# A change to a kernel

A Trainium2 kernel in raw Bass. Each change is traced through the code before it is run; then its result is given, and at the end why.

## The inputs

From the reference program:

~~~python
D_MODEL = 1024
BATCH = 1
SEQ = 256
DEPTH = 2
DEC_BATCH = 8
DEC_SEQ = 1
PAST_LEN = 2048
PAGE_SIZE = 128
N_A_LAYERS = DEPTH // 2
N_B_LAYERS = DEPTH - N_A_LAYERS
ML_HEADS = 4
ML_DK = 128
ML_DV = 256
ML_CHUNK = 128
ML_IN_W = 2 * ML_HEADS * ML_DK + 2 * ML_HEADS * ML_DV + 2 * ML_HEADS
ML_FORGET_BIAS = 3.0
M_INIT = -1e30
MLA_HEADS = 8
NOPE_DIM = 128
ROPE_DIM = 64
V_DIM = 128
Q_LORA = 384
KV_LORA = 256
ROPE_THETA = 10000.0
Q_BLOCK = 128
N_EXPERTS = 64
TOP_K = 8
N_GROUPS = 8
TOPK_GROUPS = 4
EXPERT_FF = 256
SHARED_FF = 256
ROUTED_SCALE = 2.5
EXPERT_BLOCK = 128
NORM_EPS = 1e-6
kernel_name = 'yoco_mlstm_mla_moe_adaln_step'
~~~

The reference program's inputs, by name, type and shape:

~~~text
x_prompt: float32 [1, 256, 1024]
x_sample: float32 [8, 1, 1024]
state_mlstm_C: float32 [1, 8, 4, 128, 256]
state_mlstm_n: float32 [1, 8, 4, 128]
state_mlstm_m: float32 [1, 8, 4]
cache_latent: float32 [160, 128, 256]
cache_krope: float32 [160, 128, 64]
page_table: int32 [8, 16]
c_prompt: float32 [1, 1024]
c_sample: float32 [8, 1024]
w_ada: float32 [2, 1024, 6144]
b_ada: float32 [2, 6144]
g_mix: float32 [2, 1024]
g_ffn: float32 [2, 1024]
w_mlstm_in: float32 [1, 1024, 3080]
b_mlstm_gates: float32 [1, 8]
g_mlstm_head: float32 [1, 1024]
w_mlstm_out: float32 [1, 1024, 1024]
w_ada_kv: float32 [1024, 2048]
b_ada_kv: float32 [2048]
g_kv_in: float32 [1024]
w_dkv: float32 [1024, 320]
g_kv_lat: float32 [256]
w_uk: float32 [256, 8, 128]
w_uv: float32 [256, 8, 128]
w_dq: float32 [1, 1024, 384]
g_q_lat: float32 [1, 384]
w_uq: float32 [1, 384, 1536]
w_mla_out: float32 [1, 1024, 1024]
w_router: float32 [2, 1024, 64]
b_router: float32 [2, 64]
w_exp_gate: float32 [2, 64, 1024, 256]
w_exp_up: float32 [2, 64, 1024, 256]
w_exp_down: float32 [2, 64, 256, 1024]
w_sh_gate: float32 [2, 1024, 256]
w_sh_up: float32 [2, 1024, 256]
w_sh_down: float32 [2, 256, 1024]
g_final: float32 [1024]
~~~

## The kernel

This version passes the check below. Parts that the changes do not touch are left out, as marked.

~~~python
from contextlib import ExitStack
import numpy as np
import concourse.bass as bass
from concourse import mybir
ALU = mybir.AluOpType
ACT = mybir.ActivationFunctionType
F32 = mybir.dt.float32
I32 = mybir.dt.int32
AX_X = mybir.AxisListType.X
P = 128
D = 1024
KC = D // P
TP = 256
TS = 8
T = TP + TS
TPAD = 3 * P
H = 4
DK, DV = 128, 256
L = 128
VA = DV + 1
AH = 8
NOPE, ROPE, VD = 128, 64, 128
QL, CL = 384, 256
PAGES, PAGE = 16, 128
E = 64
# ... lines 26 to 32 left out
RING = 6
TILE = 2048
# ... lines 35 to 44 left out
C_EPS = C_VALID + 3
# ... lines 46 to 52 stand in the diff
    c[:, C_ID:C_ID + P] = np.eye(P)
# ... lines 54 to 71 left out
    c[:, C_EPS] = EPS
# ... lines 73 to 78 stand in the diff
        self.eng, self.sem, self.base, self.n = eng, sem, base, 0
    def step(self, ins):
        self.n += 1
        ins.then_inc(self.sem, 1)
        self.eng.wait_ge(self.sem, self.base + self.n)
# ... lines 84 to 86 left out
def rep(ap, axis, n):
    a = ap.unsqueeze(axis)
    shape = list(a.shape)
    shape[axis] = n
    return a.to_broadcast(shape)
def decoder_step(nc, a, outs):
    (y_p, y_s, o_pC, o_pn, o_pm, o_plat, o_pkr, o_sC, o_sn, o_sm, o_slat, o_skr) = outs
    ctx = ExitStack()
    with ctx:
        def sb(name, shape, dt=F32):
            return ctx.enter_context(nc.sbuf_tensor(name, shape, dt))
# ... lines 98 to 104 stand in the diff
        sems = {}
        def ev(name):
            if name not in sems:
                sems[name] = ctx.enter_context(nc.semaphore("s_" + name))
            return sems[name]
# ... lines 110 to 112 left out
        ps = ctx.enter_context(nc.psum_tensor("ps", [P, 8, 512], F32))
        ring = sb("ring", [P, RING, TILE])
        cst = sb("cst", [P, NCONST])
        xT = sb("xT", [P, KC, T])
        hT = sb("hT", [P, KC, TPAD])
        xn = sb("xn", [P, KC, T])
        rs = sb("rs", [P, 4, T])
# ... lines 120 to 126 stand in the diff
        small = sb("small", [P, 512])
        niter = sb("niter", [1, 2], I32)
        blk_e = sb("blk_e", [1, 2, E], I32)
# ... lines 130 to 136 stand in the diff
        one_col = cst[:, C_ONES:C_ONES + 1]
        B_MIX, B_FFN, B_KV, B_FIN, B_HEAD, B_LAT, B_QL = 0, 16, 32, 40, 48, 56, 58
        def carve():
            at = [0]
            def take(*shape, parts=P, dt=F32):
# ... lines 142 to 148 stand in the diff
                    names = "abcd"[:len(shape)]
                    v = v.rearrange(f"p ({' '.join(names)}) -> p {' '.join(names)}",
                                    **{k: s for k, s in zip(names, shape)})
                return v
            return take
# ... lines 154 to 160 stand in the diff
        projT = take(24, T)
# ... lines 162 to 177 left out
        row_wi = take(L + 24, parts=H)
# ... lines 179 to 185 stand in the diff
        v_row = rows_s[:, 2 * H * DK:2 * H * DK + H * DV]
        def tile_k(w, c0, n):
            return w.rearrange("(k p) n -> p k n", p=P)[:, :, c0:c0 + n]
# ... lines 189 to 203 stand in the diff
        sgs = take(2, T)
        rt = take(12, 3, E)
# ... lines 206 to 233 left out
        take = carve()
# ... lines 235 to 276 left out
        def pair_slots(l, j, u):
            s = (first_slot[l] + 3 * u) % RING
            return (ring if j == 0 else ring_b)[:, s:s + 3, :]
# ... lines 280 to 298 stand in the diff
                down = a["w_exp_down"][l].rearrange("e (p k) n -> e p (k n)", p=P)
                def one(w, e):
                    return w[e] if isinstance(e, int) else w[bass.ds(e, 1)].rearrange("e p m -> p (e m)")
                def pair_tiles(j, es, wait):
                    for u in range(2):
                        v = pair_slots(l, j, u)
                        for x, w in enumerate((gate, up)):
                            wait("gu", j, u, x)
                            sp.dma_start(v[:, x, :], one(w, es[u])
                                         ).then_inc(ev(f"gu_in{l}_{j}"), 16)
                    for u in range(2):
                        wait("dn", j, u, 2)
                        sp.dma_start(pair_slots(l, j, u)[:, 2, :], one(down, es[u])
                                     ).then_inc(ev(f"dn_in{l}_{j}"), 16)
                def steady(i):
                    def wait(what, j, u, x):
                        if u == 0 and x in (0, 2):
                            sp.wait_ge(ev(f"{what}{l}"), i * 2 + j)
# ... lines 317 to 322 left out
                sp.wait_ge(ev("table"), 2 * l + 2)
# ... lines 324 to 330 left out
            def first_a(what, j, u, x):
                if j == 0:
                    sp.wait_ge(ev("usedA"), N_A - RING + 3 * u + x + 1)
                elif what == "gu" and u == 0 and x == 0:
                    sp.wait_ge(ev("x_out"), KC)
                    sp.wait_ge(ev("stored"), 64)
            n0 = experts(0, first_a)
            for q, (src, k, cols) in enumerate(tiles_b):
                s = (B_SLOT + q) % RING
                if q < RING:
                    sp.wait_ge(ev("dn0" if s % 3 == 2 else "gu0"), n0 * 2)
                else:
                    sp.wait_ge(ev("usedB"), q - RING + 1)
                sp.dma_start(slot(s, k, cols), src).then_inc(ev(f"loadedB{s}"), 16)
            def first_b(what, j, u, x):
                if j == 0:
                    sp.wait_ge(ev("usedB"), N_B - RING + 3 * u + x + 1)
                elif what == "gu" and u == 0 and x == 0:
                    sp.wait_ge(ev("x1_out"), KC)
                    sp.wait_ge(ev("stored1"), 64)
            experts(1, first_b)
        @block.scalar
        def _(act):
            A = nc.scalar
# ... lines 355 to 363 stand in the diff
            for l in range(2):
                load(rowB[B_MIX + 8 * l:B_MIX + 8 * l + 8, :], a["g_mix"][l].rearrange("(r n) -> r n", n=P), "in_cols")
# ... lines 366 to 369 left out
            load(rowB[B_LAT:B_LAT + 2, :], a["g_kv_lat"].rearrange("(r n) -> r n", n=P), "in_cols")
            load(rowB[B_QL:B_QL + 3, :], a["g_q_lat"][0].rearrange("(r n) -> r n", n=P), "in_cols")
# ... lines 372 to 382 stand in the diff
                    chain.mark(A.activation(rs[:, r, 0:cols], ps[:, bank + r, 0:cols], ACT.Ln, bias=eps_col,
                                            scale=1.0 / width))
# ... lines 385 to 387 left out
            act.wait_ge(ev("in_cst"), 16)
            norm_root("mix0", 2, D, 1)
            act.wait_ge(ev("rows_used"), 1)
            with nc.allow_non_contiguous_dma(reason="a few numbers"):
                load(wg, w_in[:, 3072:3080].rearrange("(k p) n -> p k n", p=P), "in_ml")
                load(small[0:H, 0:2], a["b_mlstm_gates"][0].rearrange("(c h) -> h c", h=H), "in_ml")
# ... lines 394 to 422 stand in the diff
                                 ).then_inc(ev("row_exps"), 1)
                    A.activation(row_wi[:, L:L + 24], rowsS[:, 10:13, :], ACT.Exp).then_inc(ev("row_exps"), 1)
            for h in range(H):
# ... lines 426 to 433 stand in the diff
                act.wait_ge(ev("logits"), l + 1)
                A.activation(rt[:, 0].rearrange("p t e -> p (t e)"), ps[:, 0, 0:3 * E], ACT.Exp, scale=-1.0
# ... lines 436 to 450 left out
                act.sem_inc(ev(f"y_stored{l}_0"), 16)
                act.sem_inc(ev(f"y_stored{l}_1"), 16)
                act.sem_inc(ev(f"y_out{l}"), 1)
                with act.Fori(0, n) as i:
                    for j in range(2):
# ... lines 456 to 458 left out
                        A.activation(hbT[:, j, :], ps[:, 6, 0:2 * P], ACT.Copy).then_inc(ev(f"hbT{l}"), 1)
                        act.wait_ge(ev(f"dn{l}"), i * 2 + (j + 2))
                        act.wait_ge(ev(f"y_stored{l}_{j}"), i * 16 + 16)
                        A.activation(yb[:, j, :], ps[:, 4:6, :].rearrange("p a n -> p (a n)"),
                                     ACT.Copy).then_inc(ev(f"y_out{l}"), 1)
                        act.wait_ge(ev(f"y_out{l}"), i * 2 + (j + 2))
                        act.dma_start(y_slots[bass.ds(i * (2 * P) + j * P, P), :], yb[:, j, :]
                                      ).then_inc(ev(f"y_stored{l}_{j}"), 16)
# ... lines 467 to 502 left out
            def cache_out(b, g):
                act.wait_ge(ev("c_turned"), b * 12 + (g + 1))
                dst = latcT[:, g // 4, (g % 4) * 512:(g % 4 + 1) * 512] if g < 8 else krcT[:, (g - 8) * 512:(g - 7) * 512]
                src = ps[:, g % 4, :] if g < 8 else ps[0:ROPE, g % 4, :]
                A.activation(dst, src, ACT.Copy).then_inc(ev("c_out_a"), 1)
            def seq_act(b, more):
# ... lines 509 to 511 left out
                A.activation(pss, pss, ACT.Exp).then_inc(ev("s_exp"), 1)
# ... lines 513 to 521 left out
            for h in range(AH):
# ... lines 523 to 526 left out
                A.activation(hT[:, h, 0:T], ps[:, h % 2, 0:T], ACT.Copy).then_inc(ev("o_T"), 1)
# ... lines 528 to 530 left out
            for t in range(3):
                n_t = P if t < 2 else TS
                act.wait_ge(ev("y_ps"), t + 1)
                A.activation(h_row[0:n_t, t, :], ps[0:n_t, 3 + 2 * (t % 2):5 + 2 * (t % 2), :].rearrange("p a n -> p (a n)"),
                             ACT.Copy).then_inc(ev("y_row"), 1)
                act.wait_ge(ev("y_row"), t + 1)
                dst = y_p[0, t * P:(t + 1) * P, :] if t < 2 else y_s.rearrange("b s d -> (b s) d")
                act.dma_start(dst, h_row[0:n_t, t, :]).then_inc(ev("y_done"), 16)
            act.wait_ge(ev("y_done"), 48)
        @block.tensor
        def _(pe):
            def mm(out, lhsT, rhs, start=True, stop=True):
                return nc.tensor.matmul(out, lhsT, rhs, start=start, stop=stop)
            def tr(out, in_, parts=P):
# ... lines 545 to 557 stand in the diff
                    ins = tr(ps[:, 2 + 2 * t + c // 4, (c % 4) * P:(c % 4 + 1) * P], x_rows[:, t, c * P:(c + 1) * P])
            for c in range(KC):
                ins = tr(ps[:, 6, 8 * c:8 * c + 8], x_rows[0:TS, 2, c * P:(c + 1) * P], TS)
            ins.then_inc(ev("turned"), 1)
            def norm_sum(tag, bank, src, groups=1):
                pe.wait_ge(ev("norm_sq"), NORM[tag])
                n = KC // groups
                for g in range(groups):
# ... lines 566 to 605 stand in the diff
                    for j in range(2):
                        if m >= 2:
                            pe.wait_ge(ev(free), m - 1)
                        for k in range(KC):
                            ins = mm(ps[:, m % 2, 0:T], w[:, k, j * P:(j + 1) * P], rhs[:, k, 0:T],
# ... lines 611 to 617 stand in the diff
                for k in range(KC):
# ... lines 619 to 636 stand in the diff
                    pe.wait_ge(ev("head_vector"), 6 * h - 4)
                    pe.wait_ge(ev("head_scalar"), 3 * h - 1)
                    pe.wait_ge(ev("head_scalar"), 3 * h)
                else:
                    pe.wait_ge(ev("row_exps"), 2)
                sel = cst[0:H, C_SEL + h * P:C_SEL + (h + 1) * P]
                mm(ps[:, 0, 0:4 * L], sel, gr[:, 8:10, :])
                mm(ps[:, 1, 0:L + 24], sel, row_wi)
                for t in range(2):
# ... lines 646 to 657 stand in the diff
                        o = ps[:, 5, (2 * j + t) * L:(2 * j + t + 1) * L]
# ... lines 659 to 662 left out
                    ins = mm(o, ones, smat[:, t, :], True, t == 0)
                    if t:
# ... lines 665 to 671 stand in the diff
                tr(ps[0:TS, 0, h * P:(h + 1) * P], smp[:, 2, h * TS:(h + 1) * TS])
            for c in range(8):
                ins = tr(ps[0:TS, 1 + c // 4, (c % 4) * P:(c % 4 + 1) * P], projT[:, 8 + c, TP:T])
# ... lines 675 to 685 stand in the diff
                for h in range(H):
                    if n >= 2:
                        pe.wait_ge(ev("s_cnew"), n - 1)
# ... lines 689 to 694 stand in the diff
            tr(ps[0:H, 6, 0:P], small[:, 16:20]).then_inc(ev("seq_ps"), 1)
            norm_sum("head", 0, xn, H)
            pe.wait_ge(ev("vec_done"), VEC["mix_h"])
            projections("A", 4, hh, "x_out")
            norm_sum("ffn0", 2, xn)
            def moe_pe(l, ph):
                pe.wait_ge(ev("h_ready"), H_READY[f"ffn{l}"])
                pe.wait_ge(ev("in_router"), 64)
# ... lines 703 to 713 left out
                for g in range(2):
# ... lines 715 to 719 left out
                    ins.then_inc(ev("used" + ph), 1)
# ... lines 721 to 732 left out
                mm(ps[0:1, 7, 137:138], over[:, 0:1], ones[0:E, 0:1]).then_inc(ev("route_ps"), 1)
# ... lines 734 to 837 left out
            for h in range(AH):
                if h % 3 == 0:
                    w = next_tile(3, 576 if h < 6 else 384)
                c0 = (h % 3) * (NOPE + ROPE)
# ... lines 842 to 975 left out
            pe.wait_ge(ev("vec_done"), VEC["y_T"])
# ... lines 977 to 984 left out
        def _(dve):
# ... lines 986 to 1000 stand in the diff
                    V.tensor_copy(xT[:, 4 * g:4 * g + 4, t * P:(t + 1) * P],
                                  ps[:, 2 + 2 * t + g, :].rearrange("p (c n) -> p c n", n=P)
                                  ).then_inc(ev("cols_out"), 1)
            V.tensor_copy(xT[:, :, TP:T], ps[:, 6, 0:64].rearrange("p (c n) -> p c n", n=TS)).then_inc(ev("cols_out"), 1)
# ... lines 1005 to 1011 stand in the diff
                dve.wait_ge(ev("norm_rs"), NORM[tag])
                step(V.tensor_tensor(xn[:, :, :], xT[:, :, :], rep(rs[:, 0, :], 1, KC), ALU.mult))
# ... lines 1014 to 1022 left out
# ... lines 1023 to 1037 stand in the diff
            step(V.tensor_scalar(gr[:, 0, 0:TP], ps[0:H, 4, 0:TP], small[0:H, 0:1], None, ALU.add))
# ... lines 1039 to 1043 left out
            V.scalar_tensor_tensor(out=gr[:, 1, 0:TP], in0=gr[:, 4, 0:TP], scalar=-1.0, in1=gr[:, 4, 0:TP],
                                   op0=ALU.mult, op1=ALU.max).then_inc(ev("vec_done"), 1)
# ... lines 1046 to 1053 left out
            def scan_rows(op, at):
                s = 1
                while s < L:
                    step(V.tensor_tensor(scan[:, :, 1 - at, 64:192], scan[:, :, at, 64:192],
                                         scan[:, :, at, 64 - s:192 - s], op))
                    at, s = 1 - at, 2 * s
                return at
            at = scan_rows(ALU.add, 0)
# ... lines 1062 to 1067 left out
            V.tensor_tensor(u_rows, i_rows, b_rows, ALU.subtract).then_inc(ev("vec_done"), 1)
            dve.wait_ge(ev("vec_done"), VEC["rows_u"])
# ... lines 1070 to 1072 left out
            at = scan_rows(ALU.max, 0)
# ... lines 1074 to 1081 left out
            step(V.tensor_tensor(rowsS[:, 8, :], rowsS[:, 7, :], rowsS[:, 1, :], ALU.max))
# ... lines 1083 to 1088 stand in the diff
            nT = smp[:, 5, :]
# ... lines 1090 to 1096 stand in the diff
                    t, c = (g - 2) // 2, 2 * (g % 2)
                    V.tensor_copy(v_tok[:, t, c:c + 2, 0:DV], bank.rearrange("p (h n) -> p h n", n=DV)
                                  ).then_inc(ev("kv_tok"), 1)
            dve.wait_ge(ev("kv_tok"), 6)
            tri = cst[:, C_TRIU:C_TRIU + P]
            for h in range(H):
                dve.wait_ge(ev("head_tensor"), 3 * h + 1)
                if h:
                    dve.wait_ge(ev("head_tensor"), 3 * h)
                ch.mark(V.tensor_scalar(wmat[:, 0, :], ps[:, 0, 0:L], small[:, 4 + h:5 + h], 0.0,
# ... lines 1107 to 1110 left out
                V.tensor_tensor(qw, projT[:, h, L:2 * L], ps[:, 1, 0:L], ALU.mult).then_inc(ev("head_vector"), 1)
# ... lines 1112 to 1119 left out
                V.tensor_scalar(nb, ones, c1[:, DV:VA], None, ALU.mult).then_inc(ev("head_vector"), 1)
# ... lines 1121 to 1123 left out
                V.tensor_copy(small[:, 16 + h:17 + h], mem[:, DV:VA]).then_inc(ev("head_vector"), 1)
# ... lines 1125 to 1128 left out
                step(V.tensor_tensor(mlx, mlx, enm, ALU.max))
# ... lines 1130 to 1135 stand in the diff
            sc_ = lambda r: smp[:, r, :].rearrange("p (h b) -> p h b", h=H)
# ... lines 1137 to 1146 left out
            dve.wait_ge(ev("seq_ps"), 2)
# ... lines 1148 to 1151 left out
            for b in range(TS):
# ... lines 1153 to 1156 left out
                for h in range(H):
                    dve.wait_ge(ev("s_outer"), n + 1)
                    c = c_half[:, (b % 4) * H + h, :]
# ... lines 1160 to 1167 stand in the diff
            step(V.tensor_scalar(sc_(8), sc_(7), -1.0, None, ALU.mult))
# ... lines 1169 to 1175 stand in the diff
                step(V.tensor_tensor(sc_(12 + j), sc_(12 + j), sc_(10 + j), ALU.add))
                step(V.tensor_tensor(hh.rearrange("p (h j) n -> p h j n", j=2)[:, :, j, TP:T], sc_(12 + j), sc_(8), ALU.mult))
            dve.wait_ge(ev("seq_ps"), 3)
            V.tensor_copy(nrow[0:H * TS, :], ps[0:H * TS, 5, 0:P]).then_inc(ev("n_rows"), 1)
            dve.wait_ge(ev("seq_ps"), 4)
            V.tensor_copy(small[0:H, 32:32 + P], ps[0:H, 6, 0:P]).then_inc(ev("n_rows"), 1)
            dve.wait_ge(ev("head_vector"), 6 * H)
            dve.wait_ge(ev("mem_stored"), 16 * H)
            square("head", xn[:, :, :], hh)
            og = projT[:, 16:24, :]
# ... lines 1186 to 1196 left out
            ins.then_inc(ev("vec_done"), 1)
            def add_gated(ph, half0, used0, gate, free):
                for m in range(KC):
                    dve.wait_ge(ev(("used" if m % 2 else "half") + ph), (used0 if m % 2 else half0) + m // 2 + 1)
                    o = ps[:, m % 2, :]
                    ch.mark(V.scalar_tensor_tensor(out=xT[:, m, 0:TP], in0=o[:, 0:TP], scalar=modT[:, gate + m, 0:1],
                                                   in1=xT[:, m, 0:TP], op0=ALU.mult, op1=ALU.add))
                    V.tensor_tensor(small[:, 200 + m * 8:208 + m * 8], o[:, TP:T], modT[:, gate + m, 1:9], ALU.mult
                                    ).then_inc(ev(free), 1)
# ... lines 1206 to 1212 stand in the diff
                ch.mark(V.memset(hT[:, :, T:TPAD], 0.0))
# ... lines 1214 to 1336 left out
                for t in range(3):
                    dve.wait_ge(ev("accT"), 3 * l + t + 1)
                    if t < 2:
                        cols = slice(t * P, (t + 1) * P)
# ... lines 1341 to 1358 left out
            V.tensor_copy(cidx, ptf).then_inc(ev("vec_done"), 1)
# ... lines 1360 to 1372 left out
            V.tensor_copy(krr, ps[0:ROPE, 4, 0:T]).then_inc(ev("vec_done"), 1)
# ... lines 1374 to 1384 left out
            V.tensor_tensor(krT[:, 0:T], krT[:, 0:T], krr, ALU.add).then_inc(ev("vec_done"), 1)
# ... lines 1386 to 1406 left out
            V.tensor_tensor(qrope, qrope, hkv[0:ROPE], ALU.add).then_inc(ev("vec_done"), 1)
            caus = cst[:, C_CAUS:C_CAUS + P]
            for n in range(8):
                t, nk, u = n // 4, P * (n // 4 + 1), n % 2
                dve.wait_ge(ev("p_scores"), n + 1)
                bank = ps[:, u, :].rearrange("p (j k) -> p j k", j=2)
# ... lines 1413 to 1427 left out
            def cache_out(b, g):
                dve.wait_ge(ev("c_turned"), b * 12 + (g + 1))
                dst = latcT[:, g // 4, (g % 4) * 512:(g % 4 + 1) * 512] if g < 8 else krcT[:, (g - 8) * 512:(g - 7) * 512]
                src = ps[:, g % 4, :] if g < 8 else ps[0:ROPE, g % 4, :]
                V.tensor_copy(dst, src).then_inc(ev("c_out_d"), 1)
            SEQ_STEPS = 5
            def seq_dve(b, more):
# ... lines 1435 to 1451 left out
                V.tensor_tensor(pss.rearrange("p (t h) -> p t h", h=AH), pss.rearrange("p (t h) -> p t h", h=AH),
                                rep(ps[:, 5, 128:136], 1, PAGES + 1), ALU.subtract).then_inc(ev("seq_vector"), 1)
# ... lines 1454 to 1486 left out
            ins.then_inc(ev("vec_done"), 1)
        @block.gpsimd
# ... lines 1489 to 1494 stand in the diff
            for v in range(2):
                pool.dma_start(y_slots[E * SLOTS:, v * 512:(v + 1) * 512].rearrange("(r p) n -> p r n", p=P),
                               rep(zero_row[:, :], 1, MAXOVER * SLOTS // P)).then_inc(ev("y_zero"), 16)
# ... lines 1498 to 1511 left out
            pool.wait_ge(ev("n_rows"), 1)
            store(o_sn[0].rearrange("b h k -> (b h) k"), nrow[0:H * TS, :], "stored")
            pool.wait_ge(ev("n_rows"), 2)
            store(o_pn[0, 0], small[0:H, 32:32 + P], "stored")
            def moe_pool(l):
# ... lines 1517 to 1527 left out
                def gather(u, b, count):
                    nc.gpsimd.tensor_copy(gidx[:, u:u + 1], idx_all[:, bass.ds(b, 1)]).then_inc(ev(f"gidx{l}"), 1)
# ... lines 1530 to 1606 left out
~~~

## The check

Each version is built for the chip and then run in the instruction-level simulator with its race detector on. The run must end, and the outputs must be finite and agree with the reference within bounds. A version can fail by a data race, a semaphore race, a deadlock, NaN or inf, wrong values, a read of memory that it has not written, or a refusal by the build. The simulator fills memory that was never written with NaN and refuses most reads of bytes that still belong to an earlier tile.

## Change 1, to the kernel above

~~~diff
--- before.py
+++ after.py
@@ -46,7 +46,8 @@
 C_SELF = C_EPS + 1
 C_PMOD = C_SELF + 8
 C_TOK = C_PMOD + 1
-NCONST = C_TOK + 3
+C_ROWS = C_TOK + 3
+NCONST = C_ROWS + 36
 def constants():
     c = np.zeros((P, NCONST), np.float32)
     i = np.arange(P)
@@ -73,6 +74,9 @@
     c[:, C_SELF:C_SELF + 8] = np.where(np.eye(P, 8) > 0, 0.0, NEG)
     c[:, C_PMOD] = i % 8
     c[:, C_TOK:C_TOK + 3] = i[:, None] + P * np.arange(3)[None, :]
+    for g in range(4):
+        for n in range(9):
+            c[32 * g + n, C_ROWS + 9 * g + n] = 1.0
     return c
 class Chain:
     def __init__(self, eng, sem, base=0):
@@ -98,7 +102,7 @@
         NORM = {tag: n + 1 for n, tag in enumerate(("mix0", "head", "ffn0", "mix1", "lat", "ql", "ffn1", "fin"))}
         H_READY = {tag: n + 1 for n, tag in enumerate(("mix0", "ffn0", "kv", "mix1", "ffn1"))}
         VEC = {tag: n + 1 for n, tag in enumerate((
-            "cs_rows", "zeros", "modkv", "gate_abs", "rows_u", "rows_m", "mix_h",
+            "cs_rows", "zeros", "gate_abs", "rows_u", "rows_m", "mix_h",
             "cache_idx", "kr_raw", "lat_T", "kr_T", "ql_T", "q_rope", "y_T"))}
         PES = {tag: n + 1 for n, tag in enumerate((
             "gates", "nT_ps", "u_ps", "kr_rot", "lat_tok_ps"))}
@@ -120,7 +124,7 @@
         modT = sb("modT", [P, NMOD, 9])
         colA = sb("colA", [P, 112])
         colB = sb("colB", [P, 61])
-        csT = sb("csT", [P, KC, 9])
+        csT = sb("csT", [P, KC, 32])
         amod = sb("amod", [P, KC, 9])
         wrt = sb("wrt", [P, 2, KC, E])
         brt = sb("brt", [P, 2, E])
@@ -130,7 +134,7 @@
         tok_i = sb("tok_i", [P, 3], I32)
         zero_i = sb("zero_i", [P, NPAIR], I32)
         zero_row = sb("zero_row", [P, 512])
-        arena = sb("arena", [P, 26900])
+        arena = sb("arena", [P, 26800])
         ident = cst[:, C_ID:C_ID + P]
         ones = cst[:, C_ONES:C_ONES + P]
         eps_col = cst[:, C_EPS:C_EPS + 1]
@@ -142,7 +146,7 @@
                 n = int(np.prod(shape))
                 v = arena[0:parts, at[0]:at[0] + n]
                 at[0] += n
-                assert at[0] <= 26900, at[0]
+                assert at[0] <= 26800, at[0]
                 if dt is not F32:
                     v = v.bitcast(dt)
                 if len(shape) > 1:
@@ -154,7 +158,7 @@
         take = carve()
         x_rows = take(3, D)
         c_rows = take(D)
-        c_sig = take(D)
+        c_exp = take(72)
         rowA = take(P)
         rowB = take(P)
         take = carve()
@@ -179,7 +183,7 @@
         smp = take(24, H * TS)
         bcs = take(H, 24)
         nrow = take(P)
-        mod_rows = arena[0:9, 0:6 * D]
+        mod_rows = take(2, 512)
         rows_s = hT[0:TS].rearrange("p c n -> p (c n)")
         k_one = rows_s[:, 0:H * DK]
         k_row = rows_s[:, H * DK:2 * H * DK]
@@ -189,15 +193,24 @@
         def slot(s, k, n):
             return ring[:, s, 0:k * n].rearrange("p (k n) -> p k n", k=k)
         w_in, w_out = a["w_mlstm_in"][0], a["w_mlstm_out"][0]
-        NADA = 24
-        straight_a = [(tile_k(a["w_ada_kv"], i * 256, 256), KC, 256) for i in range(8)]
-        straight_a += [(tile_k(w_in, i * 256, 256), KC, 256) for i in range(12)]
-        straight_a += [(tile_k(w_out, i * 256, 256), KC, 256) for i in range(4)]
+        ADA = [(a["w_ada"][r // 3], r % 3) if r < 6 else (a["w_ada_kv"], 0) for r in range(7)]
+        ada_tiles = [(w[k * P:(k + 1) * P, c * 2048:(c + 1) * 2048], 1, 2048) for w, c in ADA for k in range(KC)]
+        in_tiles = [(tile_k(w_in, i * 256, 256), KC, 256) for i in range(12)]
+        out_tiles = [(tile_k(w_out, i * 256, 256), KC, 256) for i in range(4)]
         def shared_tiles(l):
             return [(tile_k(a["w_sh_gate"][l], 0, FF), KC, FF), (tile_k(a["w_sh_up"][l], 0, FF), KC, FF),
                     (a["w_sh_down"][l].rearrange("(k p) n -> p k n", p=P), 2, D)]
-        straight_a += shared_tiles(0)
-        N_A = 2 * NADA + len(straight_a)
+        straight_a = ada_tiles[0:KC]
+        for i in range(12):
+            straight_a += [in_tiles[i]] + ada_tiles[KC + 2 * i:KC + 2 * i + 2]
+        straight_a += ada_tiles[KC + 24:]
+        IN_AT = [KC + 3 * i for i in range(12)]
+        OUT_AT = len(straight_a)
+        straight_a += out_tiles + shared_tiles(0)
+        N_A = len(straight_a)
+        def ada_at(r, k):
+            n = KC * r + k
+            return n if n < KC else n + 1 + (n - KC) // 2 if n < KC + 24 else n + 12
         take = carve()
         shT = take(KC, T)
         hs = take(2, T)
@@ -280,19 +293,11 @@
         block = ctx.enter_context(nc.Block())
         @block.sync
         def _(sp):
-            w_ada = [a["w_ada"][l].rearrange("(k p) n -> p k n", p=P) for l in range(2)]
-            for s in range(RING):
-                sp.dma_start(slot(s, KC, 256), w_ada[0][:, :, s * 256:(s + 1) * 256]
-                             ).then_inc(ev(f"loadedA{s}"), 16)
-            for l in range(2):
-                with sp.Fori(1 - l, NADA // RING) as i:
-                    for s in range(RING):
-                        sp.wait_ge(ev("usedA"), i * RING + (l * NADA - RING + s + 1))
-                        sp.dma_start(slot(s, KC, 256), w_ada[l][:, :, bass.ds(i * (RING * 256) + s * 256, 256)]
-                                     ).then_inc(ev(f"loadedA{s}"), 16)
-            for n, (src, k, cols) in enumerate(straight_a):
-                sp.wait_ge(ev("usedA"), 2 * NADA - RING + n + 1)
-                sp.dma_start(slot(n % RING, k, cols), src).then_inc(ev(f"loadedA{n % RING}"), 16)
+            for q, (src, k, cols) in enumerate(straight_a):
+                if q >= RING:
+                    sp.wait_ge(ev("usedA"), q - RING + 1)
+                dst = slot(q % RING, k, cols) if k > 1 else ring[:, q % RING, :]
+                sp.dma_start(dst, src).then_inc(ev(f"loadedA{q % RING}"), 16)
             def experts(l, first):
                 gate = a["w_exp_gate"][l].rearrange("e (p k) n -> e p (k n)", p=P)
                 up = a["w_exp_up"][l].rearrange("e (p k) n -> e p (k n)", p=P)
@@ -355,9 +360,9 @@
             chain = Chain(act, ev("act_steps"))
             def load(dst, src, what):
                 act.dma_start(dst, src).then_inc(ev(what), 16)
-            load(cst[:, :], a["consts"], "in_cst")
             load(c_rows[0:1, :], a["c_prompt"], "in_c")
             load(c_rows[1:9, :], a["c_sample"], "in_c")
+            load(cst[:, :], a["consts"], "in_cst")
             for l in range(2):
                 load(rowA[48 * l:48 * l + 48, :], a["b_ada"][l].rearrange("(r n) -> r n", n=P), "in_cols")
             load(rowA[96:112, :], a["b_ada_kv"].rearrange("(r n) -> r n", n=P), "in_cols")
@@ -372,11 +377,13 @@
             for t in range(2):
                 load(x_rows[:, t, :], a["x_prompt"][0, t * P:(t + 1) * P, :], "in_x")
             load(x_rows[0:TS, 2, :], a["x_sample"].rearrange("b s d -> (b s) d"), "in_x")
-            for l in range(2):
-                load(wrt[:, l], a["w_router"][l].rearrange("(k p) n -> p k n", p=P), "in_router")
-                load(brt[:, l], a["b_router"][l:l + 1, :].to_broadcast([P, E]), "in_router")
-            act.wait_ge(ev("in_c"), 32)
-            A.activation(c_sig[0:9, :], c_rows[0:9, :], ACT.Exp, scale=-1.0).then_inc(ev("c_exp"), 1)
+            act.wait_ge(ev("turned"), 1)
+            A.activation(c_exp, ps[:, 0, 0:72], ACT.Exp, scale=-1.0).then_inc(ev("c_exp"), 1)
+            def turn_out(r):
+                act.wait_ge(ev("usedA"), ada_at(r, KC - 1) + 1)
+                if r >= 2:
+                    act.wait_ge(ev("mod_turned"), r - 1)
+                A.activation(mod_rows[:, r % 2, :], ps[:, 7, :], ACT.Copy).then_inc(ev("mod_row"), 1)
             def norm_root(tag, bank, width, n, reps=1, cols=T):
                 act.wait_ge(ev("norm_sum"), NORM[tag])
                 for r in range(reps):
@@ -394,29 +401,18 @@
                 load(rowsS[:, 0, :], a["state_mlstm_m"][0].rearrange("b h -> h b"), "in_ml")
             load(nrow[0:H * TS, :], a["state_mlstm_n"][0].rearrange("b h k -> (b h) k"), "in_ml")
             load(c_half, a["state_mlstm_C"][0, 0:4].rearrange("b h k v -> k (b h) v"), "in_c0")
-            act.sem_inc(ev("mod_row"), 2)
-            for l in range(2):
-                if l:
-                    act.wait_ge(ev("mod_turned"), l)
-                with act.Fori(0, NADA // RING) as i:
-                    for s in range(RING):
-                        act.wait_ge(ev("usedA"), i * RING + (l * NADA + s + 1))
-                        A.activation(mod_rows[:, bass.ds(i * (RING * 256) + s * 256, 256)], ps[0:9, 4 + s % 2, 0:256],
-                                     ACT.Copy).then_inc(ev("mod_row"), 1)
-            act.wait_ge(ev("mod_turned"), 2)
-            for q in range(8):
-                act.wait_ge(ev("usedA"), 2 * NADA + q + 1)
-                A.activation(mod_rows[:, q * 256:(q + 1) * 256], ps[0:9, 4 + q % 2, 0:256], ACT.Copy
-                             ).then_inc(ev("mod_row"), 1)
+            turn_out(0)
             act.wait_ge(ev("vec_done"), VEC["gate_abs"])
             chain.step(A.activation(gr[:, 2, 0:TP], gr[:, 1, 0:TP], ACT.Exp, scale=-1.0))
             chain.mark(A.activation(rowsS[:, 3, :], rowsS[:, 2, :], ACT.Exp, scale=-1.0))
             chain.step(A.activation(gr[:, 3, 0:TP], gr[:, 2, 0:TP], ACT.Ln, bias=one_col[0:H]))
             A.activation(rowsS[:, 4, :], rowsS[:, 3, :], ACT.Ln, bias=one_col[0:H]).then_inc(ev("gate_ln"), 1)
             for m in range(24):
-                act.wait_ge(ev("usedA" if m % 2 else "halfA"), (2 * NADA + 8 if m % 2 else 0) + m // 2 + 1)
+                act.wait_ge(ev("usedA" if m % 2 else "halfA"), (IN_AT[m // 2] if m % 2 else m // 2) + 1)
                 fn, scale = (ACT.Exp, -1.0) if m >= 16 else (ACT.Copy, DK ** -0.5 if 4 <= m < 8 else 1.0)
                 A.activation(projT[:, m, :], ps[:, m % 2, 0:T], fn, scale=scale).then_inc(ev("proj_out"), 1)
+                if m % 8 == 7:
+                    turn_out(m // 8 + 1)
                 if m == 11:
                     act.wait_ge(ev("vec_done"), VEC["rows_m"])
                     A.activation(row_wi[:, 0:L], gr[:, 8, L:2 * L], ACT.Exp, bias=small[0:H, 2:3], scale=-1.0
@@ -426,8 +422,12 @@
                 act.wait_ge(ev("head_vector"), 6 * h + 1)
                 A.activation(wmat, wmat, ACT.Exp, scale=-1.0).then_inc(ev("head_scalar"), 1)
                 A.activation(enm, ps[:, 0, 2 * L:4 * L], ACT.Exp, scale=-1.0).then_inc(ev("head_scalar"), 1)
+                if h == 2:
+                    turn_out(4)
                 act.wait_ge(ev("head_vector"), 6 * h + 2)
                 A.activation(bcs[:, h, :], ps[:, 1, L:L + 24], ACT.Copy).then_inc(ev("head_scalar"), 1)
+            turn_out(5)
+            turn_out(6)
             norm_root("head", 0, DV, 1, reps=4)
             norm_root("ffn0", 2, D, 1)
             def moe_act(l):
@@ -545,13 +545,13 @@
                 return nc.tensor.matmul(out, in_, ident[0:parts, 0:parts], start=True, stop=True,
                                         is_transpose=True)
             pe.wait_ge(ev("in_cst"), 16)
+            pe.wait_ge(ev("in_c"), 32)
+            for c in range(KC):
+                ins = tr(ps[:, 0, 9 * c:9 * c + 9], c_rows[0:9, c * P:(c + 1) * P], 9)
+            ins.then_inc(ev("turned"), 1)
             pe.wait_ge(ev("in_cols"), 12 * 16)
             tr(ps[:, 1, 0:112], rowA[0:112, :], 112)
             tr(ps[:, 1, 112:173], rowB[0:61, :], 61).then_inc(ev("turned"), 1)
-            pe.wait_ge(ev("vec_done"), VEC["cs_rows"])
-            for c in range(KC):
-                ins = tr(ps[:, 0, 9 * c:9 * c + 9], c_sig[0:9, c * P:(c + 1) * P], 9)
-            ins.then_inc(ev("turned"), 1)
             pe.wait_ge(ev("in_x"), 48)
             for t in range(2):
                 for c in range(KC):
@@ -566,40 +566,47 @@
                     for c in range(n):
                         ins = mm(ps[:, bank + g, 0:T], ones, src[:, g * n + c, 0:T], c == 0, c == n - 1)
                 ins.then_inc(ev("norm_sum"), 1)
-            pe.wait_ge(ev("cols_out"), 8)
-            norm_sum("mix0", 2, xn)
-            def ada_product(w, bank):
-                for k in range(KC):
-                    ins = mm(ps[0:9, bank, 0:256], csT[:, k, :], w[:, k, :], k == 0, k == KC - 1)
-                ins.then_inc(ev("usedA"), 1)
-            def turn_mod(l, bank, chunks):
-                pe.wait_ge(ev("mod_row"), 2 + NADA * l + chunks // 2)
-                for m in range(chunks):
-                    ins = tr(ps[:, bank, 9 * m:9 * m + 9], mod_rows[:, m * P:(m + 1) * P], 9)
-                ins.then_inc(ev("mod_turned"), 1)
-            for l in range(2):
-                with pe.Fori(0, NADA // RING) as i:
-                    for s in range(RING):
-                        pe.wait_ge(ev("mod_row"), i * RING + (l * NADA + s + 1))
-                        pe.wait_ge(ev(f"loadedA{s}"), i * 16 + (16 + l * 16 * (NADA // RING)))
-                        ada_product(slot(s, KC, 256), 4 + s % 2)
-                turn_mod(l, 6 + l, 48)
             at = [0]
             def next_tile(k, n):
                 q = at[0]
                 at[0] += 1
-                if q < len(straight_a):
-                    pe.wait_ge(ev(f"loadedA{q % RING}"), 16 * (2 * NADA // RING + q // RING + 1))
+                if q < N_A:
+                    pe.wait_ge(ev(f"loadedA{q % RING}"), 16 * (q // RING + 1))
                     return slot(q % RING, k, n)
-                q -= N_A - 2 * NADA
+                q -= N_A
                 s = (B_SLOT + q) % RING
                 pe.wait_ge(ev(f"loadedB{s}"), 16 * (q // RING + 1))
                 return slot(s, k, n)
-            for q in range(8):
-                pe.wait_ge(ev("mod_row"), 2 * NADA + q + 1)
-                ada_product(next_tile(KC, 256), 4 + q % 2)
-            turn_mod(2, 0, 16)
-            def projections(ph, tiles, rhs, free):
+            def turn_mod(r):
+                pe.wait_ge(ev("mod_row"), r + 1)
+                if r:
+                    pe.wait_ge(ev("mod_in"), r)
+                for q in range(4):
+                    ins = mm(ps[:, 3, 300 + 36 * q:336 + 36 * q], mod_rows[:, r % 2, q * P:(q + 1) * P],
+                             cst[:, C_ROWS:C_ROWS + 36])
+                ins.then_inc(ev("mod_turned"), 1)
+            ada_next = [0]
+            def ada(tiles):
+                for _ in range(tiles):
+                    r, k = divmod(ada_next[0], KC)
+                    ada_next[0] += 1
+                    assert at[0] == ada_at(r, k)
+                    if r >= 2 and k == 2:
+                        turn_mod(r - 1)
+                    w = next_tile(1, 2048)
+                    if r and k == 0:
+                        pe.wait_ge(ev("mod_row"), r)
+                    for g in range(4):
+                        ins = mm(ps[32 * g:32 * g + 32, 7, :], csT[:, k, :], w[:, 0, g * 512:(g + 1) * 512],
+                                 k == 0, k == KC - 1)
+                    ins.then_inc(ev("usedA"), 1)
+            pe.wait_ge(ev("vec_done"), VEC["cs_rows"])
+            ada(4)
+            pe.wait_ge(ev("cols_out"), 7)
+            norm_sum("mix0", 2, xn)
+            ada(4)
+            turn_mod(0)
+            def projections(ph, tiles, rhs, free, between=0):
                 m = 0
                 for q in range(tiles):
                     w = next_tile(KC, 256)
@@ -611,7 +618,7 @@
                                      k == 0, k == KC - 1)
                         ins.then_inc(ev(("used" if j else "half") + ph), 1)
                         m += 1
-            pe.wait_ge(ev("vec_done"), VEC["modkv"])
+                    ada(between)
             pe.wait_ge(ev("h_ready"), H_READY["mix0"])
             pe.wait_ge(ev("in_ml"), 64)
             for g in range(2):
@@ -619,18 +626,18 @@
                     ins = mm(ps[0:H, 4 + g, 0:T], wg[:, k, 4 * g:4 * g + 4], hT[:, k, 0:T], k == 0, k == KC - 1)
             ins.then_inc(ev("pe_done"), 1)
             tr(ps[:, 2, 300:332], nrow[0:H * TS, :], H * TS).then_inc(ev("pe_done"), 1)
-            projections("A", 12, hT, "proj_out")
+            projections("A", 12, hT, "proj_out", between=2)
             pe.wait_ge(ev("proj_out"), 24)
             pe.wait_ge(ev("vec_done"), VEC["rows_u"])
             for t in range(2):
                 ins = tr(ps[:, 3, 4 * t:4 * t + 4], gr[:, 5, t * L:(t + 1) * L], H)
             ins.then_inc(ev("pe_done"), 1)
             for g in range(6):
-                if g >= 4:
-                    pe.wait_ge(ev("kv_tok"), g - 3)
+                if g >= 3:
+                    pe.wait_ge(ev("kv_tok"), g - 2)
                 t, c0 = (g, 4) if g < 2 else ((g - 2) // 2, 8 + 4 * (g % 2))
                 for c in range(4):
-                    ins = tr(ps[:, 4 + g % 4, c * P:(c + 1) * P], projT[:, c0 + c, t * L:(t + 1) * L])
+                    ins = tr(ps[:, 4 + g % 3, c * P:(c + 1) * P], projT[:, c0 + c, t * L:(t + 1) * L])
                 ins.then_inc(ev("kv_tok_ps"), 1)
             for h in range(H):
                 if h:
@@ -646,12 +653,14 @@
                     ins = mm(ps[:, 2, t * L:(t + 1) * L], projT[:, 4 + h, t * L:(t + 1) * L],
                              projT[:, h, t * L:(t + 1) * L])
                 ins.then_inc(ev("head_tensor"), 1)
+                ada(2)
                 pe.wait_ge(ev("head_vector"), 6 * h + 3)
                 if not h:
                     pe.wait_ge(ev("kv_tok"), 6)
                 for t in range(2):
                     ins = mm(ps[:, 3 + t, 0:VA], ka[:, t, :], v_tok[:, t, h, :])
                 ins.then_inc(ev("head_tensor"), 1)
+                ada(1)
                 pe.wait_ge(ev("head_vector"), 6 * h + 4)
                 for t in range(2):
                     for j in range(2):
@@ -665,7 +674,7 @@
                         ins = mm(o, nb, qw, False, True)
                 ins.then_inc(ev("head_tensor"), 1)
             pe.wait_ge(ev("seq_prod"), 1)
-            mm(ps[:, 7, 0:2 * H * TS], ones, smp[:, 0:2, :]).then_inc(ev("seq_ps"), 1)
+            mm(ps[:, 6, 256:256 + 2 * H * TS], ones, smp[:, 0:2, :]).then_inc(ev("seq_ps"), 1)
             pe.wait_ge(ev("seq_prod"), 2)
             pe.wait_ge(ev("head_vector"), 6 * H)
             for h in range(H):
@@ -675,11 +684,13 @@
             ins.then_inc(ev("seq_ps"), 1)
             n = 0
             for b in range(TS):
+                if b < 6:
+                    ada(2)
                 if b % 4 == 0:
                     pe.wait_ge(ev(f"in_c{b // 4}"), 16)
                 for h in range(H):
                     for j in range(2):
-                        ins = mm(ps[:, 7, 64 + (h * 2 + j) * TS + b:64 + (h * 2 + j) * TS + b + 1],
+                        ins = mm(ps[:, 6, 320 + (h * 2 + j) * TS + b:320 + (h * 2 + j) * TS + b + 1],
                                  c_half[:, (b % 4) * H + h, j * P:(j + 1) * P], projT[:, h, TP + b:TP + b + 1])
                 ins.then_inc(ev("s_qc"), 1)
                 pe.wait_ge(ev("s_kone"), b + 1)
@@ -689,6 +700,7 @@
                     mm(ps[:, 3 + n % 2, 0:DV], k_one[:, h * P:(h + 1) * P], v_row[:, h * DV:(h + 1) * DV]
                        ).then_inc(ev("s_outer"), 1)
                     n += 1
+            turn_mod(6)
             pe.wait_ge(ev("seq_prod"), 3)
             tr(ps[0:H * TS, 5, 0:P], smp[:, 4, :]).then_inc(ev("seq_ps"), 1)
             pe.wait_ge(ev("head_vector"), 6 * H - 1)
@@ -986,15 +998,16 @@
             V = nc.vector
             ch = Chain(dve, ev("dve_steps"))
             step = ch.step
+            step(V.memset(csT[:, :, :], 0.0))
             dve.wait_ge(ev("c_exp"), 1)
-            step(V.tensor_scalar(c_sig[0:9, :], c_sig[0:9, :], 1.0, None, ALU.add))
-            step(V.reciprocal(c_sig[0:9, :], c_sig[0:9, :]))
-            V.tensor_tensor(c_sig[0:9, :], c_sig[0:9, :], c_rows[0:9, :], ALU.mult).then_inc(ev("vec_done"), 1)
-            dve.wait_ge(ev("turned"), 1)
+            step(V.tensor_scalar(c_exp, c_exp, 1.0, None, ALU.add))
+            step(V.reciprocal(c_exp, c_exp))
+            V.tensor_tensor(csT[:, :, 0:9], c_exp.rearrange("p (c n) -> p c n", n=9),
+                            ps[:, 0, 0:72].rearrange("p (c n) -> p c n", n=9), ALU.mult
+                            ).then_inc(ev("vec_done"), 1)
+            dve.wait_ge(ev("turned"), 2)
             V.tensor_copy(colA[:, :], ps[:, 1, 0:112]).then_inc(ev("cols_out"), 1)
             V.tensor_copy(colB[:, :], ps[:, 1, 112:173]).then_inc(ev("cols_out"), 1)
-            dve.wait_ge(ev("turned"), 2)
-            V.tensor_copy(csT[:, :, :], ps[:, 0, 0:72].rearrange("p (c n) -> p c n", n=9)).then_inc(ev("cols_out"), 1)
             dve.wait_ge(ev("turned"), 3)
             for t in range(2):
                 for g in range(2):
@@ -1005,7 +1018,7 @@
             step(V.tensor_copy(tok_i[:, :], cst[:, C_TOK:C_TOK + 3]))
             ch.mark(V.memset(zero_row[:, :], 0.0))
             dve.memset(zero_i[:, :], 0).then_inc(ev("vec_done"), 1)
-            dve.wait_ge(ev("cols_out"), 8)
+            dve.wait_ge(ev("cols_out"), 7)
             def square(tag, dst, src):
                 V.tensor_tensor(dst, src, src, ALU.mult).then_inc(ev("norm_sq"), 1)
             def normalise(tag):
@@ -1023,15 +1036,15 @@
             square("mix0", xn[:, :, :], xT[:, :, :])
             dve.wait_ge(ev("norm_sum"), NORM["mix0"])
             dve.nop().then_inc(ev("rows_used"), 1)
-            for l in range(2):
-                dve.wait_ge(ev("mod_turned"), l + 1)
-                step(V.tensor_tensor(modT[:, 48 * l:48 * l + 48, :],
-                                     ps[:, 6 + l, 0:432].rearrange("p (m n) -> p m n", n=9),
-                                     rep(colA[:, 48 * l:48 * l + 48], 2, 9), ALU.add))
-            dve.wait_ge(ev("mod_turned"), 3)
-            V.tensor_tensor(modT[:, 96:112, :], ps[:, 0, 0:144].rearrange("p (m n) -> p m n", n=9),
-                            rep(colA[:, 96:112], 2, 9), ALU.add).then_inc(ev("vec_done"), 1)
+            def mod_add(r):
+                dve.wait_ge(ev("mod_turned"), r + 1)
+                V.tensor_tensor(modT[:, 16 * r:16 * r + 16, :].rearrange("p (g q) n -> p g q n", g=4),
+                                ps[:, 3, 300:444].rearrange("p (q g n) -> p g q n", q=4, g=4),
+                                rep(colA[:, 16 * r:16 * r + 16].rearrange("p (g q) -> p g q", g=4), 3, 9), ALU.add
+                                ).then_inc(ev("mod_in"), 1)
             normalise("mix0")
+            mod_add(0)
+            dve.wait_ge(ev("mod_in"), 1)
             modulate("mix0", hT, B_MIX, 0, 8)
             dve.wait_ge(ev("pe_done"), PES["gates"])
             dve.wait_ge(ev("in_ml"), 64)
@@ -1083,6 +1096,8 @@
             ch.mark(V.tensor_tensor(rowsS[:, 10, :], rowsS[:, 7, :], rowsS[:, 8, :], ALU.subtract))
             ch.mark(V.tensor_tensor(rowsS[:, 11, :], rowsS[:, 1, :], rowsS[:, 8, :], ALU.subtract))
             V.tensor_scalar(rowsS[:, 12, :], rowsS[:, 8, :], -1.0, None, ALU.mult).then_inc(ev("vec_done"), 1)
+            mod_add(1)
+            mod_add(2)
             dve.wait_ge(ev("pe_done"), PES["u_ps"])
             step(V.tensor_copy(small[:, 4:12], ps[:, 3, 0:8]))
             ch.mark(V.memset(v_tok[:, :, :, DV:VA], 1.0))
@@ -1090,7 +1105,7 @@
             ch.mark(V.tensor_copy(nT, ps[:, 2, 300:332]))
             for g in range(6):
                 dve.wait_ge(ev("kv_tok_ps"), g + 1)
-                bank = ps[:, 4 + g % 4, :]
+                bank = ps[:, 4 + g % 3, :]
                 if g < 2:
                     V.tensor_copy(k_tok[:, g, :], bank).then_inc(ev("kv_tok"), 1)
                 else:
@@ -1130,6 +1145,8 @@
                 step(V.reciprocal(mlx, mlx))
                 V.tensor_tensor(hh[:, 2 * h:2 * h + 2, 0:TP], ps[:, 5, :].rearrange("p (j n) -> p j n", j=2),
                                 rep(mlx, 1, 2), ALU.mult).then_inc(ev("head_vector"), 1)
+                if h in (0, 3):
+                    mod_add(3 if h == 0 else 4)
             qs = projT[:, 0:4, TP:T]
             ks = projT[:, 4:8, TP:T]
             vs = projT[:, 8:16, TP:T].rearrange("p (h j) b -> p h j b", j=2)
@@ -1160,8 +1177,10 @@
                     V.scalar_tensor_tensor(out=c, in0=c, scalar=bcs[:, h, b:b + 1], in1=ps[:, 3 + n % 2, 0:DV],
                                            op0=ALU.mult, op1=ALU.add).then_inc(ev("s_cnew"), 1)
                     n += 1
+                if b == 3:
+                    mod_add(5)
             dve.wait_ge(ev("seq_ps"), 1)
-            dots = ps[:, 7, 0:64].rearrange("p (r h b) -> p r h b", r=2, h=H)
+            dots = ps[:, 6, 256:320].rearrange("p (r h b) -> p r h b", r=2, h=H)
             ch.mark(V.tensor_tensor(sc_(6), dots[:, 0], wa, ALU.mult))
             step(V.tensor_tensor(sc_(7), dots[:, 1], wi, ALU.mult))
             step(V.tensor_tensor(sc_(7), sc_(7), sc_(6), ALU.add))
@@ -1169,7 +1188,7 @@
             step(V.tensor_tensor(sc_(8), sc_(8), sc_(7), ALU.max))
             step(V.tensor_tensor(sc_(8), sc_(8), em, ALU.max))
             step(V.reciprocal(sc_(8), sc_(8)))
-            qc = ps[:, 7, 64:128].rearrange("p (h j b) -> p h j b", h=H, j=2)
+            qc = ps[:, 6, 320:384].rearrange("p (h j b) -> p h j b", h=H, j=2)
             for j in range(2):
                 ch.mark(V.tensor_tensor(sc_(10 + j), qc[:, :, j, :], wi, ALU.mult))
                 step(V.tensor_tensor(sc_(12 + j), vs[:, :, j, :], sc_(6), ALU.mult))
@@ -1206,7 +1225,9 @@
                 dve.wait_ge(ev(free), KC)
                 step(V.tensor_tensor(xT[:, :, TP:T], xT[:, :, TP:T],
                                      small[:, 200:264].rearrange("p (c b) -> p c b", b=8), ALU.add))
-            add_gated("A", 12, 2 * NADA + 20, 16, "x_out")
+            mod_add(6)
+            dve.wait_ge(ev("mod_in"), 7)
+            add_gated("A", 12, OUT_AT, 16, "x_out")
             square("ffn0", xn[:, :, :], xT[:, :, :])
             def moe_dve(l, ph):
                 k0 = 48 * l
@@ -1489,6 +1510,9 @@
         def _(pool):
             def store(dst, src, what):
                 pool.dma_start(dst, src).then_inc(ev(what), 16)
+            for l in range(2):
+                pool.dma_start(wrt[:, l], a["w_router"][l].rearrange("(k p) n -> p k n", p=P)).then_inc(ev("in_router"), 16)
+                pool.dma_start(brt[:, l], a["b_router"][l:l + 1, :].to_broadcast([P, E])).then_inc(ev("in_router"), 16)
             pool.wait_ge(ev("vec_done"), VEC["zeros"])
             pool.dma_start(slot_token.rearrange("(p b) o -> p (b o)", p=P), zero_i[:, :]).then_inc(ev("slots_zero"), 16)
             pool.wait_ge(ev("h_ready"), H_READY["mix0"])
~~~

### Trace

1. Hunks in order.
 - Constants: `C_ROWS`, 36 one-hot columns.
 - `VEC` loses "modkv". `csT` grows to 32 columns, the arena shrinks to 26800. `c_exp` replaces `c_sig`, and `mod_rows` becomes `take(2, 512)`.
 - Tile list: ada tiles [128, 2048] are interleaved with `in_tiles`, indexed by `IN_AT`, `OUT_AT`, `ada_at`.
 - sync: one straight load loop.
 - scalar: load order, `c_exp` from bank 0, `turn_out(0..6)` reading bank 7.
 - tensor: c transposes first; `ada` into bank 7; `turn_mod` into bank 3 columns 300:444; `kv_tok` banks 4 to 6; dots and qc move to bank 6.
 - vector: zeroed `csT`, `mod_add(0..6)` reading bank 3, dots and qc read from bank 6.
 - gpsimd: four router loads.

2. Do the tile indices agree? `straight_a` is 8 ada tiles, 12 groups of 3 (44), 24 more ada tiles (68 = `OUT_AT`), then 4 + 3, giving `N_A` = 75. The old value was 48 + 27 = 75, so later slot phases are unchanged. `ada_at`: n=7 gives 7, n=8 gives 9, n=10 gives 12, n=31 gives 43, n=32 gives 44, n=55 gives 67. In-tile i sits at 8+3i. Heads consume 12 ada tiles and the sequence loop 6×2, so 32+12+12 = 56. The assert `at[0] == ada_at(r, k)` holds.

3. Load ring: tile q waits `usedA >= q-5`, and its reader waits `loadedA{q%6} >= 16*(q//6+1)`. q=0 needs 16, q=6 needs 32, q=74 needs 208. Each slot has at most one load in flight. The counts match.

4. `ada` operands: `csT[:, k, :]` is 128×32, output `ps[32g:32g+32, 7, :]` is 512 fp32, one bank, starting at a legal column tile. The Trainium skill's PSUM page makes the clear per bank and quadrant, so each quadrant's `k == 0` start serves its own group. Columns 9..31 of `csT` come from `step(V.memset(csT[:, :, :], 0.0))`, so all 128 rows of bank 7 are written before `turn_out` copies them. No NaN enters the one-hot product.

5. Layout: `turn_mod` puts block q, group g, row n at 300+36q+9g+n. Its 128 columns are chunk 4g+q of region r. `mod_add` reads `p (q g n) -> p g q n` and writes `(g q)`. The bias uses the same order. Three free dimensions per operand fit the three 3-D patterns, and only one tensor input is in PSUM. Values agree.

6. Could the new waits lock up? Projection group 5 reaches r=2, k=2 and calls `turn_mod(1)`, needing `mod_row` 2. ACT gives it after m=7, whose `turn_out(1)` waits `usedA >= 20`, reached at the end of group 3. `turn_mod(2)` in group 9 needs `mod_in` 2, from `mod_add(1)` after rows_m, which depends on gates issued earlier. Head 0's tiles 32, 33 need `mod_row` 4, given after m=23. `turn_out(4)` at h=2 waits for tile 39, consumed by that head's `ada(2)`. Tile 40 then waits `mod_row` 5. `turn_mod(4)` falls on tile 42, in head 3's `ada(2)`, with `mod_in` 4 from head 0. Tile 47 is consumed at b=1, tile 48 at b=2 needs `mod_row` 6, and tile 50 at b=3 calls `turn_mod(5)`. All have earlier producers, so no cycle is visible.

7. Which engine holds bank 3 when `turn_mod` writes it? `turn_mod(0)` follows `cols_out >= 7`, and the first `mod_add` follows it. `turn_mod(1)` and `(2)` run during projections, when bank 3 has no other user. Those are closed by `pe.wait_ge(ev("mod_in"), r)`.

8. Head 0: PE issues `mm(ps[:, 3 + t, 0:VA], ka..., v_tok...)` and increments `head_tensor` to 2. Next comes `ada(1)`, tile 34: r=4, k=2, hence `turn_mod(3)`. Its waits are `mod_row >= 4` (after m=23) and `mod_in >= 3` (`mod_add(2)`, before the heads). Both are already met. It writes `ps[:, 3, 300:444]`, all partitions. The increment just released the consumer of bank 3; the consumer's lines 1112 to 1119 are left out, so this place alone is not conclusive.

9. The sequence loop has printed readers. DVE reads `in1=ps[:, 3 + n % 2, 0:DV]` and increments `s_cnew`. PE waits `s_cnew >= n-1`. At the end of b=2 the last product is n=11, which waited for 10, so only reads n=0..9 are known done. Read n=10 is in bank 3 and may be under way. At b=3, tile 50 calls `turn_mod(5)`, waiting `mod_row >= 6` and `mod_in >= 5`. Neither follows read n=10: `mod_add(4)` ran after head 3, and `turn_out(5)` waits only for `usedA`. PE then writes bank 3 columns 300:444 while DVE reads 0:256 of it.

10. The reverse: DVE does `mod_add(5)` after b=3, with `s_cnew` at 16. PE's n=16 goes to bank 3 and needs `s_cnew >= 15`, plus `in_c1` and `s_kone` events. Is `s_kone` a guard? Its producer is left out. But `turn_mod(6)` after the loop repeats the pattern: the last wait was `s_cnew >= 30`, covering n=0..29, and read n=30 is in bank 3. Its `mod_in >= 6` comes from b=3, too early to help.

11. Do disjoint columns excuse it? The Trainium skill's PSUM page says a TensorE write against a VectorE access in one bank and quadrant collides even at disjoint columns. The bytes themselves do not overlap, so a byte-only detector would see nothing here.

12. Bank 6: PE transposes into `ps[0:H, 6, 0:P]` after `seq_prod` 3 and `head_vector` 6H-1. DVE reads dots and qc at 256:384 of bank 6 after the last `s_outer`. The old code had these in bank 7. The printed waits do not order the transpose with those reads, though `seq_prod`'s producer is left out.

13. Remaining places. `kv_tok` with three banks waits g-2: g=3 needs 1, g=5 needs 3, right for reuse at distance 3. `turn_out` against the next region in bank 7 is closed by `pe.wait_ge(ev("mod_row"), r)`. `mod_rows` reuse is closed by `mod_turned >= r-1`. Router loads total 64, which PE awaits. The early c path reads bank 0 on ACT, then DVE after `c_exp`. SBUF grows 37+184-100 = 121 words per partition; the total cannot be formed, nor the carve sum behind the assert.

14. Weighing: indices, values and waits hold. The fault is the shared bank 3, where `turn_mod(5)` and `turn_mod(6)` write with nothing ordering them after reads n=10 and n=30, and likely head 0 earlier. The forecast is a PSUM bank conflict. The doubt is whether the check sees conflicts on disjoint columns.

Verdict before the run: it fails with a data race (chance of passing: 36 in 100).

### Result

The version failed with a data race.

~~~text
PsumBankConflict: PSUM bank conflict (core 0): PE WRITE(ps) and the earlier DVE READ(ps) both use PSUM bank 3, partitions 0-31, and nothing orders them: the earlier instruction is DVE instruction #69 and engine PE is only synchronized with DVE instructions through #68.
Prior Instruction I-4107 : DVE TensorTensor wait:S[s_mod_turned]>=3 out=[dt.float32@modT_set+288:[[1008, 128], [1, 144]]] in=[dt.float32@ps_set+1836:[[4096, 128], [9, 4], [36, 4], [1, 9]], dt.float32@colA_set+32:[[112, 128], [1, 16], [0, 9]]] op=AluOpType.add  update:S[s_mod_in]++1
Current Instruction I-1651 :  PE Matmult wait:S[s_vec_done]>=4 out=[dt.float32@ps_set+1536:[[4096, 128], [1, 4]]] in=[dt.float32@cst_set:[[1860, 4], [1, 4]], dt.float32@arena_set+18761:[[26800, 4], [1, 128]]] start_tensor_calc=True stop_tensor_calc=True is_transpose=True tile_size=(32, 128) tile_position=(0, 0) 
~~~

## Trying a fix

The earlier instruction is the DVE add of `mod_add(2)`: it waits `mod_turned` 3, reads bank 3 from column 300 and raises `mod_in`. The current one is PE's transpose into `ps[:, 3, 4 * t:4 * t + 4]`. PE has waited for `rows_u`, which precedes that add; `turn_mod(2)` asked only for `mod_in` 2. Step 7 missed this closing read. The change set it off by placing `turn_mod` in bank 3. PE must wait for `mod_in` 3 there.

The same slip needs `mod_in` 5 before product n=0, 6 before n=16, and `s_cnew` 12 and 32 before `turn_mod(5)` and `turn_mod(6)`. Head 0's `ada(1)` belongs after `head_vector` 6h+4, likely the last bank 3 read. Step 12's transpose fits bank 7, free after `mod_row` 7.

~~~diff
--- before.py
+++ after.py
@@ -630,4 +630,5 @@
             pe.wait_ge(ev("proj_out"), 24)
             pe.wait_ge(ev("vec_done"), VEC["rows_u"])
+            pe.wait_ge(ev("mod_in"), 3)
             for t in range(2):
                 ins = tr(ps[:, 3, 4 * t:4 * t + 4], gr[:, 5, t * L:(t + 1) * L], H)
@@ -661,6 +662,6 @@
                     ins = mm(ps[:, 3 + t, 0:VA], ka[:, t, :], v_tok[:, t, h, :])
                 ins.then_inc(ev("head_tensor"), 1)
+                pe.wait_ge(ev("head_vector"), 6 * h + 4)
                 ada(1)
-                pe.wait_ge(ev("head_vector"), 6 * h + 4)
                 for t in range(2):
                     for j in range(2):
@@ -685,4 +686,8 @@
             n = 0
             for b in range(TS):
+                if b in (0, 4):
+                    pe.wait_ge(ev("mod_in"), 5 + b // 4)
+                if b == 3:
+                    pe.wait_ge(ev("s_cnew"), b * H)
                 if b < 6:
                     ada(2)
@@ -701,9 +706,10 @@
                        ).then_inc(ev("s_outer"), 1)
                     n += 1
+            pe.wait_ge(ev("s_cnew"), H * TS)
             turn_mod(6)
             pe.wait_ge(ev("seq_prod"), 3)
             tr(ps[0:H * TS, 5, 0:P], smp[:, 4, :]).then_inc(ev("seq_ps"), 1)
             pe.wait_ge(ev("head_vector"), 6 * H - 1)
-            tr(ps[0:H, 6, 0:P], small[:, 16:20]).then_inc(ev("seq_ps"), 1)
+            tr(ps[0:H, 7, 0:P], small[:, 16:20]).then_inc(ev("seq_ps"), 1)
             norm_sum("head", 0, xn, H)
             pe.wait_ge(ev("vec_done"), VEC["mix_h"])
@@ -1198,5 +1204,5 @@
             V.tensor_copy(nrow[0:H * TS, :], ps[0:H * TS, 5, 0:P]).then_inc(ev("n_rows"), 1)
             dve.wait_ge(ev("seq_ps"), 4)
-            V.tensor_copy(small[0:H, 32:32 + P], ps[0:H, 6, 0:P]).then_inc(ev("n_rows"), 1)
+            V.tensor_copy(small[0:H, 32:32 + P], ps[0:H, 7, 0:P]).then_inc(ev("n_rows"), 1)
             dve.wait_ge(ev("head_vector"), 6 * H)
             dve.wait_ge(ev("mem_stored"), 16 * H)
~~~

Each bank 3 hand-over between `turn_mod`, `mod_add` and the other products now has a wait that counts the last DVE read, and the bank 6 transpose moves to a bank already drained by ACT. Every new wait has a producer that needs only work PE issued earlier, so no deadlock is visible. No space is added. The remaining risk is a left-out read of bank 3 after `head_vector` 6h+4, or another hidden user of a moved bank. A pass is likely. Chance of passing: 80 in 100.

The patched version passed the check.

The run confirms that the reported pair and every bank conflict the check can see are gone; the patched version was not run on a chip. The patch cures the fault and keeps the change, but no hunk was tested alone.

"`s_cnew` 12 and 32" is more than needed: reads n=10 and n=30 need 11 and 31. Moving `ada(1)` guesses at left-out lines, and it puts that call behind the wait in all four heads though only head 0's calls `turn_mod`. Whether the waits for `mod_in` 5 and 6 are needed is open too: PE already awaits `s_kone` before products n=0 and n=16, and the producer of `s_kone` is left out.

## Why change 1 failed

The deciding rule comes from the message and agrees with the Trainium skill's PSUM page: TensorE and VectorE in one bank and quadrant collide even at disjoint columns, so a chip would be exposed whenever the two overlap in time. That is not run.

The u transposes also stand in the kernel before the change. There the modulation went through banks 4 to 7 and 0, so bank 3 held no such read.

The trace in hindsight. The forecast was right, but through other pairs in bank 3; the reported one was passed over. Steps 8 to 11 decided it, by mechanism. Step 7 is false where it says "Those are closed by `pe.wait_ge(ev("mod_in"), r)`". Step 13 is false: "37+184-100 = 121"; it is 36+184-100 = 120. Step 9 is false where it says that `turn_out(5)` "waits only for `usedA`": it also waits for `mod_turned` 4, which PE raises in head 0, so read n=10 stays uncovered. The result settles step 14's doubt: disjoint columns are caught.

Step 8 and parts of 10 and 12 rested on left-out lines. The failing run did not reach the places of steps 9 and 10; the patched version puts waits there. Step 12's bank 6 suspicion stays unproved; the patched version moves that transpose to bank 7.

To carry over. When a value is newly parked in a PSUM bank, list every user of that bank in the quadrants it takes, whatever the columns, and check that its write and its read are ordered against each access there by another engine, not only against the next write of the same kind.
